# A change to a kernel

A Trainium2 kernel in Tile. Each change is traced through the code before it is run; then its result is given, and at the end why.

## The inputs

From the reference program:

~~~python
D_MODEL = 2048
BATCH = 1
SEQ = 256
DEPTH = 1
HEAD_DIM = 128
N_HEADS_SB = 8
N_HEADS_DSA = 8
N_IDX_HEADS = 16
IDX_DIM = 64
TOPK_MAX = 256
D_FF = 5632
CONV_WIDTH = 3
N_BUCKETS = 32
MAX_DISTANCE = 128
Q_BLOCK = 128
EPS = 1e-6
W_SB = N_HEADS_SB * HEAD_DIM
W_DSA = N_HEADS_DSA * HEAD_DIM
IN_SIZES = (W_SB, W_SB, W_SB, W_DSA, W_DSA, W_DSA,
            N_IDX_HEADS * IDX_DIM, IDX_DIM, N_IDX_HEADS, D_MODEL, D_MODEL)
P_IN = 3 * W_SB + 3 * W_DSA + N_IDX_HEADS * IDX_DIM + IDX_DIM + N_IDX_HEADS + 2 * D_MODEL
N_MIXERS = 3
GLA_HEADS = 4
GLA_DK = D_MODEL // 2
GLA_DV = D_MODEL
GLA_HK = GLA_DK // GLA_HEADS
GLA_HV = GLA_DV // GLA_HEADS
GLA_RANK = 16
GLA_TAU = 16.0
GLA_CHUNK = 64
GLA_IN = 2 * GLA_DK + 2 * GLA_DV + GLA_RANK
POOL_WINDOWS = (2, 4, 8, 16)
POOL_GROUPS = 4
POOL_GW = D_MODEL // POOL_GROUPS
DIFF_HEADS = 8
DIFF_HD = D_MODEL // DIFF_HEADS // 2
DIFF_VD = 2 * DIFF_HD
REL_BUCKETS = 32
REL_MAX_DIST = 128
N_GLA = (DEPTH + 2) // N_MIXERS
def setup_inputs(seed=0):
    out = dict(first_inputs(seed))
    for name, value in second_inputs(seed + 1).items():
        if name != "x":
            out[name + "_2"] = value
    return out
def setup_inputs(seed=0):
    import zlib
    import numpy as np
    out = dict(_drawn_inputs(seed))
    spreads = {}
    factors = {'b_ada': 3.927, 'conv_b': 8.0, 'gla_b_a_2': 3.24, 'gla_g_norm_2': 6.832}
    for name, (base, spread) in spreads.items():
        noise = np.random.default_rng([zlib.crc32(name.encode()), seed]).standard_normal(out[name].shape)
        drawn = base * np.exp(spread * noise) if base else spread * noise
        out[name] = __import__('jax').numpy.asarray(drawn.astype(out[name].dtype))
    for name, factor in factors.items():
        out[name] = (out[name] * factor).astype(out[name].dtype)
    return out
~~~

## The kernel

This version passes the check below. Parts that the changes do not touch are left out, as marked.

~~~python
from collections import deque
from contextlib import ExitStack
import numpy as np
import concourse.bass as bass
import concourse.tile as tile
from concourse import mybir
from concourse._compat import with_exitstack
F32 = mybir.dt.float32
F32R = mybir.dt.float32r
I32 = mybir.dt.int32
AF = mybir.ActivationFunctionType
ALU = mybir.AluOpType
P = 128
S = 256
D = 2048
KD = D // P
FF = 5632
KF = FF // P
NH = 8
NIX = 16
TOPK = 64
EPS = 1e-6
NEG = -1e30
QSCALE = 128.0 ** -0.5
N_SLOTS = 65
LEVELS = (128, 64, 32, 16, 8, 4, 2, 1)
class Core:
    def __init__(self, ctx, tc, ap):
        self.tc, self.nc, self.ap = tc, tc.nc, ap
        self.wp = ctx.enter_context(tc.tile_pool(name="wp", bufs=3))
        self.cp = ctx.enter_context(tc.tile_pool(name="cp", bufs=1))
        self.sp = ctx.enter_context(tc.tile_pool(name="sp", bufs=3))
        self.ar = ctx.enter_context(tc.tile_pool(name="ar", bufs=1))
        self.dp = ctx.enter_context(tc.tile_pool(name="dp", bufs=1, space=bass.MemoryType.DRAM))
        self.ps = ctx.enter_context(tc.tile_pool(name="ps", bufs=4, space=bass.MemoryType.PSUM))
        self.slots = deque(range(N_SLOTS))
        self.held = {}
        self.bg = deque()
        self.modq = deque()
        self.rate = self.credit = 0.0
        self.mark = None
        self.dso, self.sbo = [None] * NH, [None] * NH
    def alloc(self, dt=F32):
        i = self.slots.popleft()
        t = self.ar.tile([P, 512], dt, name=f"slot{i}", tag=f"slot{i}", bufs=1)
        self.held[id(t)] = (i, t)
        return t
    def big(self, dt=F32):
        return self.ar.tile([P, 2048], dt, name="big", tag="big", bufs=1)
    def free(self, *ts):
        for t in ts:
            self.slots.append(self.held.pop(id(t))[0])
    def scr(self, n):
        if n <= S:
            return self.sp.tile([P, S], F32, name="t1", tag="t1", bufs=7)
        return self.sp.tile([P, 512], F32, name="t2", tag="t2", bufs=4)[:, :n]
    def acc(self):
        return self.ps.tile([P, 2, S], F32, name="acc", tag="acc", bufs=4)
    def misc(self):
        return self.ps.tile([P, 512], F32, name="misc", tag="misc", bufs=4)
    def pump(self, n=1):
        for _ in range(n):
            if self.bg:
                self.bg.popleft()()
    def drain(self):
        while self.bg:
            self.bg.popleft()()
    def weights(self, src, n):
        nc = self.nc
        with self.tc.high_priority(offset=120):
            raw = self.wp.tile([P, 1024], F32, name="raw", tag="raw", bufs=8)
            nc.sync.dma_start(raw[:, :n], src)
            hi = self.wp.tile([P, 1024], F32R, name="hi", tag="hi", bufs=3)
            lo = self.wp.tile([P, 1024], F32R, name="lo", tag="lo", bufs=3)
            self.mark = nc.scalar.copy(hi[:, :n], raw[:, :n])
            nc.vector.tensor_sub(lo[:, :n], raw[:, :n], hi[:, :n])
        self.credit += self.rate
        if self.credit >= 1.0:
            self.credit -= 1.0
            self.mod_step()
        return hi, lo
    def dense_b(self, src, kt, hs, evac, pump=0):
        nc = self.nc
        acc = self.acc()
        k = 0
        while k < kt:
            kn = min(8, kt - k)
            hi, lo = self.weights(src[:, k * P:(k + kn) * P], kn * P)
            for j in range(kn):
                w = slice(j * P, (j + 1) * P)
                x = hs[k + j]
                nc.tensor.matmul(acc, hi[:, w], x, start=(k + j == 0), stop=False, skip_group_check=True)
                nc.tensor.matmul(acc[:, 1], lo[:, w], x[:, 0], start=False, stop=(k + j == kt - 1),
                                 skip_group_check=True)
            k += kn
            self.pump(pump)
        evac(acc)
    def mm3(self, out, hi, lo, x, first, last):
        nc = self.nc
        mm = dict(skip_group_check=True)
        nc.tensor.matmul(out, hi, x[:, 0], start=first, stop=False, **mm)
        nc.tensor.matmul(out, hi, x[:, 1], start=False, stop=False, **mm)
        nc.tensor.matmul(out, lo, x[:, 0], start=False, stop=last, **mm)
    def dense_3(self, src, kt, hs, evac, pump=0):
        acc = self.acc()[:, 0]
        for k in range(0, kt, 8):
            hi, lo = self.weights(src[:, k * P:(k + 8) * P], 1024)
            for j in range(8):
                w = slice(j * P, (j + 1) * P)
                self.mm3(acc, hi[:, w], lo[:, w], hs[k + j], k + j == 0, k + j == kt - 1)
            self.pump(pump)
        evac(acc)
    def dense_wide(self, src, kt, hs, evacs, pump=0):
        nc = self.nc
        nn = len(evacs)
        kn = 8 // nn
        accs = [self.acc() for _ in evacs]
        for k0 in range(0, kt, kn):
# ... lines 119 to 127 left out
        for acc, evac in zip(accs, evacs):
            evac(acc)
    def dense_a(self, src, hs, evac, pump=0):
        nc = self.nc
        a2 = (self.acc(), self.acc())
        for kp in range(KD // 2):
            hi, lo = self.weights(src[:, kp * 1024:(kp + 1) * 1024], 1024)
            for j in range(2):
                k = 2 * kp + j
                w = slice(j * 512, (j + 1) * 512)
                for t in range(2):
                    tt = slice(t * P, (t + 1) * P)
                    o = a2[t].rearrange("p a b -> p (a b)")
                    nc.tensor.matmul(o, hs[k][:, 0, tt], hi[:, w], start=(k == 0), stop=False)
# ... lines 142 to 145 left out
        for t in range(2):
            evac(t, a2[t].rearrange("p a b -> p (a b)"))
    def evac_sum(self, out, acc, r=None, scale=1.0):
        nc = self.nc
        t = self.scr(256)
        nc.scalar.copy(t, acc[:, 1])
        nc.vector.tensor_add(out, acc[:, 0], t)
        if r is not None:
            nc.vector.scalar_tensor_tensor(out, out, scale, r, op0=ALU.mult, op1=ALU.mult)
    def put_split(self, dst, src):
        nc = self.nc
        nc.scalar.copy(dst[:, :S], src)
        nc.vector.tensor_sub(dst[:, S:], src, dst[:, :S])
    @staticmethod
    def hl(slot):
        return slot.rearrange("p (a b) -> p a b", a=2)
    def mod_col(self, ci, j):
        nc = self.nc
        n = ci * KD + j
        m = self.mod[ci][:, j:j + 1]
        for hf in range(2):
            c = slice(hf * 1024, (hf + 1) * 1024)
            raw = self.wp.tile([P, 1024], F32, name="raw", tag="raw", bufs=8)
            nc.sync.dma_start(raw, self.ap["w_ada"][n, :, c])
            init = m if hf else self.vec["b_ada"][:, n:n + 1]
            nc.vector.tensor_tensor_reduce(out=raw, in0=raw, in1=self.c_act[:, c], scale=1.0, scalar=init,
                                           op0=ALU.mult, op1=ALU.add, accum_out=m)
    def mod_step(self, n=1):
        for _ in range(n):
            if self.modq:
                self.mod_col(*self.modq.popleft())
    def stat_begin(self, two=False):
        self.st = self.alloc()
        self.st_two, self.st_n = two, 0
    def stat_add(self, x, k, g=None):
        nc = self.nc
        w = 512 if self.st_two else S
        self.sq = dst = self.st if self.st_n == 0 else self.scr(w)
        nc.scalar.activation(dst[:, :S], x, AF.Square)
        if self.st_two:
            nc.scalar.activation(dst[:, S:], x, AF.Square, scale=g[:, k:k + 1])
        if 0 < self.st_n < KD - 1:
            nc.vector.tensor_add(self.st[:, :w], self.st[:, :w], dst[:, :w])
        self.st_n += 1
        if self.st_n == KD - 2 and self.mark is not None:
            with self.tc.issue_after(self.mark.ins):
                nc.scalar.activation(self.warm, self.eps, AF.Sqrt)
    def rstd(self, out, ms, dim):
        nc = self.nc
        nc.scalar.activation(out, ms, AF.Sqrt, bias=self.eps, scale=1.0 / dim)
        nc.vector.reciprocal(out, out)
    def spread(self, out, col):
        nc = self.nc
        m = self.misc()
        dg = self.scr(256)
        for t in range(2):
            c = slice(t * P, (t + 1) * P)
            nc.vector.tensor_scalar_mul(dg[:, c], self.ident, col[:, t:t + 1])
        nc.tensor.matmul(m[:, :S], self.ones, dg, start=True, stop=True)
        nc.scalar.copy(out, m[:, :S])
    def stat_end(self):
        nc = self.nc
        m = self.misc()
        nq = 4 if self.st_two else 2
        for i, st in enumerate((self.st, self.sq)):
            for q in range(nq):
                nc.tensor.matmul(m[:, q:q + 1], st[:, q * P:(q + 1) * P], self.ones[:, 0:1],
                                 start=(i == 0 and q == 0), stop=(i == 1 and q == nq - 1), skip_group_check=True)
        self.free(self.st)
        self.rt = self.sp.tile([P, 4], F32, name="rt", tag="rt", bufs=2)
        rt = self.rt
        self.rstd(rt[:, :2], m[:, :2], D)
        self.rs = self.alloc()
        r1, r2 = self.rs[:, :S], self.rs[:, S:]
        if not self.st_two:
            self.spread(r1, rt[:, :2])
            return r1
        nc.vector.tensor_mul(rt[:, 2:4], rt[:, :2], rt[:, :2])
        nc.vector.tensor_mul(rt[:, 2:4], rt[:, 2:4], m[:, 2:4])
        self.rstd(rt[:, 2:4], rt[:, 2:4], D)
        nc.vector.tensor_mul(rt[:, 2:4], rt[:, 2:4], rt[:, :2])
        self.spread(r2, rt[:, 2:4])
        self.spread(r1, rt[:, :2])
        return r1, r2
    def h_mod(self, x, k, rstd, g, sh):
        nc = self.nc
        u, v = self.scr(256), self.scr(256)
        gc, sc = g[:, k:k + 1], sh[:, k:k + 1]
        nc.vector.tensor_mul(u, x, rstd)
        s = self.alloc(F32R)
        nc.scalar.activation(s[:, :S], u, AF.Identity, bias=sc, scale=gc)
        nc.vector.tensor_scalar(v, u, gc, sc, op0=ALU.mult, op1=ALU.add)
        nc.vector.tensor_sub(s[:, S:], v, s[:, :S])
        return s
    def h_scaled(self, x, gc):
        nc = self.nc
        s = self.alloc(F32R)
        nc.scalar.activation(s[:, :S], x, AF.Copy, scale=gc)
        nc.vector.scalar_tensor_tensor(s[:, S:], x, gc, s[:, :S], op0=ALU.mult, op1=ALU.subtract)
        return s
    def setup(self):
        nc, ap = self.nc, self.ap
        self.ones = self.cp.tile([P, P], F32, name="ones")
        nc.vector.memset(self.ones, 1.0)
        self.eps = self.cp.tile([P, 1], F32, name="eps")
        nc.vector.memset(self.eps, EPS)
        self.warm = self.cp.tile([P, 1], F32, name="warm")
        self.mod = [self.cp.tile([P, KD], F32, name=f"mod{i}") for i in range(6)]
        self.c_act = self.big()
        nc.sync.dma_start(self.c_act[0:1, :], ap["c"])
        for i in range(4):
            c = slice(i * 512, (i + 1) * 512)
            m = self.misc()
            nc.tensor.matmul(m, self.ones[0:1, :], self.c_act[0:1, c], start=True, stop=True)
            nc.scalar.activation(self.c_act[:, c], m, AF.Silu)
        self.vec = {}
        off = 0
        nv = sum(w for _, w in VECS)
        vt = self.cp.tile([P, nv], F32, name="vecs")
        nc.sync.dma_start(vt, ap["vecs"])
        for n, w in VECS:
            self.vec[n] = vt[:, off:off + w]
            off += w
    def load_consts(self):
        nc, ap = self.nc, self.ap
        cst = self.cp.tile([P, 512], F32, name="cst")
        nc.sync.dma_start(cst, ap["cst"])
        self.ident, self.tri, self.u2, self.ut = cst[:, :128], cst[:, 128:256], cst[:, 256:512], cst[:, 256:384]
    def rel_bias(self):
        nc, ap = self.nc, self.ap
        oh = self.alloc()
        nc.sync.dma_start(oh[:32, :383], ap["onehot"])
        rb = self.cp.tile([32, NH], F32, name="rb")
        nc.sync.dma_start(rb, ap["rel_bias"])
        g = self.dp.tile([NH, P, 383], F32, name="skew")
        self.bias = [self.alloc() for _ in range(4)]
        def rows():
            m = self.misc()
            nc.tensor.matmul(m[:NH, :383], rb, oh[:32, :383], start=True, stop=True)
            e = self.scr(384)
            nc.scalar.copy(e[:NH, :383], m[:NH, :383])
            nc.sync.dma_start(g, e[:NH, :383].unsqueeze(1).broadcast_to([NH, P, 383]))
            self.free(oh)
        def head(h):
            src = g[h].rearrange("p q -> (p q)")[127:127 + P * 382].rearrange("(p q) -> p q", q=382)[:, :S]
            nc.sync.dma_start(self.bias[h // 2][:, (h % 2) * S:(h % 2 + 1) * S], src)
        return [rows] + [lambda h=h: head(h) for h in range(NH)]
    def ix_prepare(self, kw, qix):
        nc = self.nc
        self.qix, self.kw = qix, kw
        self.kdup = self.alloc()
        nc.sync.dma_start(self.kdup[64:128, :S], kw[0:64, :S])
        m = self.misc()
        self.wix = self.cp.tile([P, 2, NIX], F32, name="wix")
        for t in range(2):
            nc.tensor.transpose(m[:, t * P:(t + 1) * P], kw[:, t * P:(t + 1) * P], self.ident)
        nc.scalar.mul(self.wix, m[:, :256].rearrange("p (a b) -> p a b", a=2)[:, :, 64:64 + NIX], NIX ** -0.5)
        self.score = self.alloc()
    def ix_head(self, h):
        nc = self.nc
        lo = (h % 2) * 64
        pr = slice(lo, lo + 64)
        q = self.qix[h // 4][pr, ((h // 2) % 2) * S:((h // 2) % 2 + 1) * S]
        k = self.kdup[pr, :S] if lo else self.kw[pr, :S]
        m = self.misc()
        nc.tensor.matmul(m[:, :256], q[:, P:], k, start=True, stop=True)
        nc.tensor.matmul(m[:, 256:384], q[:, :P], k[:, :P], start=True, stop=True)
        r = self.scr(384)
        nc.scalar.activation(r, m[:, :384], AF.Relu, scale=64 ** -0.5)
        for t, c in ((1, slice(0, 256)), (0, slice(256, 384))):
            w = self.wix[:, t, h:h + 1]
# ... lines 317 to 321 left out
    def ix_fill(self):
        self.nc.vector.tensor_add(self.score[:, :384], self.score[:, :384], self.cneg[:, :384])
        self.free(*self.qix, self.kw, self.kdup)
    def ix_round(self, i):
        nc = self.nc
        for c in (slice(0, 256), slice(256, 384)):
            m8 = self.sp.tile([P, 8], F32, name="m8", tag="m8", bufs=4)
            nc.vector.max(m8, self.score[:, c])
            nc.vector.match_replace(self.score[:, c], m8, self.score[:, c], -3e38)
    def ix_select(self):
        nc = self.nc
        nc.vector.tensor_scalar(self.score[:, :384], self.score[:, :384], -2e38, NEG, op0=ALU.is_gt, op1=ALU.mult)
        nc.vector.tensor_add(self.score[:, :384], self.score[:, :384], self.cneg[:, :384])
        self.free(self.cneg)
    def ds_head(self, h):
# ... lines 337 to 339 left out
        st = {}
        def logits():
# ... lines 342 to 348 left out
            mx = self.sp.tile([P, 4], F32, name="mx", tag="mx", bufs=4)
# ... lines 350 to 378 left out
    def sb_group(self, heads):
        nc = self.nc
        st = {}
        def scores(h):
            q, k = self.sbqk[h][:, :S], self.sbqk[h][:, S:]
            m = self.misc()
            nc.tensor.matmul(m[:, :256], k[:, :P], q, start=True, stop=False, skip_group_check=True)
            nc.tensor.matmul(m[:, 256:384], k[:, P:], q[:, P:], start=False, stop=False, skip_group_check=True)
            e = self.scr(384)
            nc.scalar.activation(e, m[:, :384], AF.Abs)
            nc.scalar.activation(e, e, AF.Exp, scale=-1.0)
            st[h] = [m, e]
        def keep(h):
            m, e = st[h]
            nc.scalar.activation(e, e, AF.Ln, bias=1.0)
            nc.vector.scalar_tensor_tensor(e, m[:, :384], 0.0, e, op0=ALU.max, op1=ALU.add)
            nc.vector.tensor_mul(e, e, self.sbm[:, :384])
            mm = dict(start=False, skip_group_check=True)
            nc.tensor.matmul(m[:, :256], self.tri, e[:, :256], stop=False, **mm)
            nc.tensor.matmul(m[:, 128:256], self.ones, e[:, 256:384], stop=False, **mm)
            nc.tensor.matmul(m[:, 256:384], self.tri, e[:, 256:384], stop=True, **mm)
            nc.vector.tensor_add(e, m[:, :384], self.sbneg[:, :384])
        def apply(h):
            m, e = st[h]
            nc.scalar.activation(e, e, AF.Exp)
            o = self.misc()
            c = slice((h % 4) * P, (h % 4 + 1) * P)
            nc.tensor.matmul(o[:, :256], self.sbv[h // 4][0][:, c], e[:, :256], start=True, stop=False,
                             skip_group_check=True)
            nc.tensor.matmul(o[:, 128:256], self.sbv[h // 4][1][:, c], e[:, 256:384], start=False, stop=True,
                             skip_group_check=True)
            self.free(self.sbqk[h])
            self.sbo[h] = self.alloc(F32R)
            self.put_split(self.sbo[h], o[:, :S])
        return ([lambda h=h: scores(h) for h in heads] + [lambda h=h: keep(h) for h in heads]
                + [lambda h=h: apply(h) for h in heads])
    def mixer(self):
        nc, ap = self.nc, self.ap
        self.setup()
        xs = [self.alloc() for _ in range(KD // 2)]
        xv = [xs[k // 2][:, (k % 2) * S:(k % 2 + 1) * S] for k in range(KD)]
        for k in range(KD // 2):
            nc.sync.dma_start(xs[k], ap["x"][k])
        self.load_consts()
        sh1, g1 = self.mod[0], self.mod[1]
        def mods(k):
            self.mod_col(1, k)
            self.mod_col(0, k)
            nc.vector.scalar_tensor_tensor(g1[:, k:k + 1], g1[:, k:k + 1], 1.0, self.vec["g_mix"][:, k:k + 1],
                                           op0=ALU.add, op1=ALU.mult)
        with self.tc.high_priority(offset=400):
            sq = [self.alloc() for _ in xs]
            for j, x in enumerate(xs):
                nc.scalar.activation(sq[j], x, AF.Square)
            for n in (4, 2, 1):
                for j in range(n):
                    nc.vector.tensor_add(sq[j], sq[2 * j] if n < 4 else sq[j], sq[2 * j + 1] if n < 4 else sq[j + 4])
            m = self.misc()
            for q in range(4):
                nc.tensor.matmul(m[:, q % 2:q % 2 + 1], sq[0][:, q * P:(q + 1) * P], self.ones[:, 0:1],
                                 start=(q == 0), stop=(q == 3), skip_group_check=True)
            self.free(*sq)
            rt = self.sp.tile([P, 4], F32, name="rt", tag="rt", bufs=2)
            self.rstd(rt[:, :2], m[:, :2], D)
            self.rs = self.alloc()
            r = self.rs[:, :S]
            self.spread(r, rt)
        mods(0)
        kw = self.alloc()
        qix = [self.alloc() for _ in range(4)]
        self.dsqk = [self.alloc() for _ in range(NH)]
        self.sbqk = [self.alloc() for _ in range(NH)]
        dst = [(kw[:, :S], 1.0)] + [(qix[j // 2][:, (j % 2) * S:(j % 2 + 1) * S], 1.0) for j in range(8)]
        for qk in (self.dsqk, self.sbqk):
            for h in range(NH):
                dst += [(qk[h][:, :S], QSCALE), (qk[h][:, S:], 1.0)]
        gates = [self.alloc() for _ in range(7)]
        dst += [(g[:, S:], 1.0) for g in gates]
        hss, hs = [], []
        def grow():
            k = len(hss)
            if k:
                mods(k)
            hss.append(self.h_mod(xv[k], k, r, g1, sh1))
            hs.append(self.hl(hss[-1]))
        def batch(b, k0, k1, ahead):
            banks = [self.acc().rearrange("p a b -> p (a b)") for _ in range(4)] + [self.misc() for _ in range(4)]
            for k in range(k0, k1):
                for _ in range(min(ahead(k), KD - len(hss))):
                    grow()
                for half in range(2):
                    hi, lo = self.weights(ap["w_in_k"][b, k, :, half * 1024:(half + 1) * 1024], 1024)
                    for j in range(8):
                        n = half * 8 + j
                        w = slice(j * P, (j + 1) * P)
                        self.mm3(banks[n // 2][:, (n % 2) * S:(n % 2 + 1) * S], hi[:, w], lo[:, w], hs[k],
                                 k == k0 and n % 2 == 0, k == k1 - 1)
            for n in range(KD):
                o, sc = dst[b * KD + n]
                a = banks[n // 2][:, (n % 2) * S:(n % 2 + 1) * S]
                if k0 == 0:
                    nc.scalar.mul(o, a, sc)
                else:
                    nc.vector.scalar_tensor_tensor(o, a, sc, o, op0=ALU.mult, op1=ALU.add)
        KA = 7
        batch(0, 0, KA, lambda k: 1)
        batch(1, 0, KA, lambda k: k % 2)
        batch(2, 0, KA, lambda k: k % 2)
        batch(0, KA, KD, lambda k: (k - KA + 1) % 2)
        with self.tc.issue_after(self.mark.ins):
            nc.scalar.preload_act_table_set("natural_log_exp_and_others")
        self.rate = 0.36
        self.modq.extend((ci, j) for ci in (2, 4, 3, 5) for j in range(KD))
        batch(1, KA, KD, lambda k: 0)
        batch(2, KA, KD, lambda k: 0)
        self.free(self.rs, *xs)
        n_b = [0]
        def nxt():
            n_b[0] += 1
            return ap["w_in_b"][n_b[0] - 1]
        def to(o, sc=1.0):
            return lambda a: nc.scalar.mul(o, a, sc)
        self.cneg = self.alloc()
        nc.sync.dma_start(self.cneg[:, :384], ap["masks"][0])
        self.bg.append(lambda: self.ix_prepare(kw, qix))
        self.bg.extend([lambda h=h: self.ix_head(h) for h in range(NIX)])
        self.bg.append(self.ix_fill)
        self.bg.extend([lambda i=i: self.ix_round(i) for i in range(TOPK // 8)])
        self.bg.append(self.ix_select)
        self.bg.extend(self.rel_bias())
        def values(i0, pump):
            out = []
            for g in range(2):
                v = [self.alloc(), self.alloc()]
                self.dense_a(ap["w_in_a"][i0 + g], hs, lambda t, a: nc.scalar.copy(v[t], a), pump)
                out.append(v)
            return out
        self.dsv = values(0, 2)
        for h in range(NH):
            self.bg.extend(self.ds_head(h))
        self.sbm, self.sbneg = self.alloc(), self.alloc()
        nc.sync.dma_start(self.sbm[:, :384], ap["masks"][1])
        nc.sync.dma_start(self.sbneg[:, :384], ap["masks"][2])
        self.sbv = values(2, 2)
        for g in range(4):
            self.bg.extend(self.sb_group((2 * g, 2 * g + 1)))
        gates += [self.alloc() for _ in range(9)]
        for n in range(7, 2 * KD):
            o = gates[n % KD][:, S:] if n < KD else gates[n % KD][:, :S]
            self.dense_3(nxt(), KD, hs, to(o), 1)
        self.drain()
        for v in self.dsv + self.sbv:
            self.free(*v)
        self.free(self.score, *self.bias, self.sbm, self.sbneg, *hss)
        osb = [self.hl(s) for s in self.sbo]
        ods = [self.hl(s) for s in self.dso]
        for n in range(KD):
            g = gates[n][:, S:]
            def gated(a):
                with self.tc.issue_after(self.mark.ins):
                    nc.scalar.activation(g, g, AF.Tanh, scale=0.5)
                nc.vector.scalar_tensor_tensor(g, g, 1.0, a, op0=ALU.add, op1=ALU.mult)
            self.dense_3(ap["w_o_dsa"][n], NH, ods, gated)
        self.rate = 0.0
        ms = []
        for n in range(KD):
            g, g2 = gates[n][:, :S], gates[n][:, S:]
            def merge(a):
                with self.tc.issue_after(self.mark.ins):
                    nc.scalar.activation(g, g, AF.Tanh, scale=0.5)
                nc.vector.scalar_tensor_tensor(g, g, 1.0, a, op0=ALU.add, op1=ALU.mult)
                nc.vector.tensor_add(g, g, g2)
                ms.append(self.h_scaled(g, 0.5))
            self.dense_3(ap["w_o_sb"][n], NH, osb, merge)
            self.free(gates[n])
        self.free(*self.sbo, *self.dso)
        xs = [self.alloc() for _ in range(KD // 2)]
        xv = [xs[k // 2][:, (k % 2) * S:(k % 2 + 1) * S] for k in range(KD)]
        for k in range(KD // 2):
            nc.sync.dma_start(xs[k], ap["x"][k])
        self.rate = 0.2 if len(self.modq) > KD else 0.0
        self.stat_begin()
        mh = [self.hl(s) for s in ms]
        for n in range(KD):
            if n < KD - 1:
                self.dense_b(ap["w_out"][n], KD, mh, lambda a: self.residual(xv, n, a, self.mod[2]))
                self.stat_add(xv[n], n)
                continue
            def last(a):
                with self.tc.high_priority(offset=600):
                    nc.vector.scalar_tensor_tensor(xv[n], a, self.mod[2][:, n:n + 1], xv[n], op0=ALU.mult,
                                                   op1=ALU.add)
                    self.stat_add(xv[n], n)
            self.dense_3(ap["w_out"][n], KD, mh, last)
        self.free(*ms)
        return xs, xv
    def residual(self, xv, n, acc, g=None):
        nc = self.nc
        t = self.scr(256)
        if g is None:
            nc.scalar.copy(t, acc[:, 1])
            nc.vector.tensor_add(xv[n], xv[n], acc[:, 0])
        else:
            gc = g[:, n:n + 1]
            nc.scalar.activation(t, acc[:, 1], AF.Copy, scale=gc)
            nc.vector.scalar_tensor_tensor(xv[n], acc[:, 0], gc, xv[n], op0=ALU.mult, op1=ALU.add)
        nc.vector.tensor_add(xv[n], xv[n], t)
    def hidden(self, j):
        if j < KF - 4:
            return self.alloc(F32R)
        i = j - (KF - 4)
        if i == 0:
            self.tail = self.big(F32R)
        return self.tail[:, i * 512:(i + 1) * 512]
    def ffn(self, xs, xv):
        nc, ap = self.nc, self.ap
        while len(self.modq) > KD:
            self.mod_step()
        self.rate = KD / (4.0 * (KF - 6))
        sh2, g2, gt2 = self.mod[3], self.mod[4], self.mod[5]
        nc.vector.scalar_tensor_tensor(g2, g2, 1.0, self.vec["g_ffn"], op0=ALU.add, op1=ALU.mult)
        r = self.stat_end()
        hss = [self.h_mod(xv[k], k, r, g2, sh2) for k in range(KD)]
        self.free(self.rs)
        hs = [self.hl(s) for s in hss]
        cw, cb = self.vec["conv_w"], self.vec["conv_b"]
        hid = []
        def unit(j):
            t = self.scr(512)
            a, y = t[:, :S], t[:, S:]
            def gate(acc):
                self.evac_sum(a, acc)
                nc.vector.tensor_scalar(y, a, cw[:, 2 * KF + j:2 * KF + j + 1], cb[:, j:j + 1], op0=ALU.mult,
                                        op1=ALU.add)
                for d in (1, 2):
                    w = cw[:, (2 - d) * KF + j:(2 - d) * KF + j + 1]
                    nc.vector.scalar_tensor_tensor(y[:, d:], a[:, :S - d], w, y[:, d:], op0=ALU.mult, op1=ALU.add)
                nc.scalar.activation(y, y, AF.Silu)
            def up(acc):
                self.evac_sum(a, acc)
                nc.vector.tensor_mul(a, a, y)
                s = self.hidden(j)
                self.put_split(s, a)
                hid.append(s)
            return [gate, up]
        self.dense_wide(ap["w_gu1_k"], KD, hs, unit(0) + unit(1))
        for j in range(2, KF):
            for i, ev in enumerate(unit(j)):
                self.dense_b(ap["w_gu1"][2 * (j - 2) + i], KD, hs, ev)
        self.free(*hss)
        hh = [self.hl(s) for s in hid]
        gf, gn = self.vec["g_final"], self.vec["norm_g"]
        g3 = self.cp.tile([P, KD], F32, name="g3")
        nc.vector.tensor_mul(g3, gf, gn[:, :KD])
        self.stat_begin(two=True)
        self.hss = []
        for n in range(KD):
            self.dense_b(ap["w_down"][n], KF, hh, lambda a: self.residual(xv, n, a, gt2))
            self.hss.append(self.h_scaled(xv[n], g3[:, n:n + 1]))
            self.stat_add(xv[n], n, gf)
        self.free(*hid[:KF - 4])
    def gla(self, xs, xv):
        nc, ap = self.nc, self.ap
        r1, r = self.stat_end()
        gf = self.vec["g_final"]
        rt = self.rt
        hss = self.hss
# ... lines 646 to 648 left out
        def alr_out(a):
            self.evac_sum(alr[:, :S], a, r)
            nc.vector.memset(alr[32:33, :S], 1.0)
            for k in range(KD):
                nc.vector.scalar_tensor_tensor(xv[k], xv[k], gf[:, k:k + 1], r1, op0=ALU.mult, op1=ALU.mult)
# ... lines 654 to 662 left out
        def decay_abs(i, t):
            m = self.misc()
            nc.tensor.matmul(m, alr[:33, t * P:(t + 1) * P], wa2[i][:33], start=True, stop=True)
            e = la[i][t]
            nc.scalar.activation(e, m, AF.Abs)
            nc.scalar.activation(e, e, AF.Exp, scale=-1.0)
            hold.append((m, e))
        def decay_log():
            for m, e in hold:
                nc.scalar.activation(e, e, AF.Ln, bias=1.0)
                nc.vector.scalar_tensor_tensor(e, m, 0.0, e, op0=ALU.min, op1=ALU.subtract)
            self.free(alr, *wa2)
        def cums(h):
            m = self.misc()
            for d in range(2):
                o = m[:, d * S:(d + 1) * S]
                i, c = h // 2, slice((h % 2) * 256 + d * P, (h % 2) * 256 + (d + 1) * P)
                nc.tensor.matmul(o, la[i][0][:, c], self.u2, start=(d == 0), stop=False, skip_group_check=True)
                nc.tensor.matmul(o[:, P:], la[i][1][:, c], self.ut, start=False, stop=(d == 1),
                                 skip_group_check=True)
            nc.scalar.mul(bt[h], m, 1.0 / 16.0)
        self.bg.extend([lambda i=i, t=t: decay_abs(i, t) for i in range(2) for t in range(2)])
        self.bg.append(decay_log)
        self.bg.extend([lambda h=h: cums(h) for h in range(4)])
        gm = self.cp.tile([P, 7 * 64], I32, name="gm")
# ... lines 688 to 693 left out
        def diag(h):
            m = self.misc()
            for i in range(2):
                for d in range(2):
                    c = slice(d * S + i * P, d * S + (i + 1) * P)
                    nc.tensor.matmul(m[:, i * P:(i + 1) * P], ks[h][:, c], qs[h][:, c],
                                     start=(i == 0 and d == 0), stop=(i == 1 and d == 1), skip_group_check=True)
            for i in range(2):
                nc.vector.tensor_mul(att[h][:, 2 * i * P:(2 * i + 1) * P], m[:, i * P:(i + 1) * P], self.ident)
# ... lines 703 to 705 left out
            def vw(s):
                return s.rearrange("p (n two m) -> p n two m", two=2, m=sz)
# ... lines 708 to 755 left out
        gno = self.cp.tile([P, 4], F32, name="gno")
        nc.vector.tensor_scalar_mul(gno, self.vec["gla_g"], 0.5)
        on = [self.alloc() for _ in range(8)]
        def out_head(h):
# ... lines 760 to 776 left out
            ro = self.sp.tile([P, 2], F32, name="ro", tag="ro", bufs=2)
# ... lines 778 to 785 left out
        self.bg.extend([lambda h=h: out_head(h) for h in range(4)])
        oss = []
        def silu(u, a):
            t = self.scr(256)
            self.evac_sum(u, a, r)
            nc.scalar.activation(t, u, AF.Tanh, scale=0.5)
            nc.vector.scalar_tensor_tensor(u, t, 1.0, u, op0=ALU.add, op1=ALU.mult)
        def gated(n, u):
            nc.vector.tensor_mul(u, u, on[n // 2][:, (n % 2) * S:(n % 2 + 1) * S])
            s = self.alloc(F32R)
            self.put_split(s, u)
            oss.append(s)
        def both(n, a):
            u = self.scr(256)
            silu(u, a)
            gated(n, u)
        early = [self.alloc(), self.alloc()]
        ev = [early[n // 2][:, (n % 2) * S:(n % 2 + 1) * S] for n in range(4)]
        for n in range(4):
            self.dense_b(wb[17 + n], KD, hs, lambda a: silu(ev[n], a), 1)
        self.drain()
        for n in range(4):
            gated(n, ev[n])
        self.free(*early)
        for n in range(4, KD):
            self.dense_b(wb[17 + n], KD, hs, lambda a: both(n, a))
        self.free(*on, *att, *hss, self.rs)
        for v in vs:
            self.free(*v)
        oh = [self.hl(s) for s in oss]
        self.stat_begin()
        self.hss = []
        gn = self.vec["norm_g"]
        for n in range(KD):
            self.dense_b(ap["gla_w_out"][n], KD, oh, lambda a: self.residual(xv, n, a))
            self.hss.append(self.h_scaled(xv[n], gn[:, KD + n:KD + n + 1]))
            self.stat_add(xv[n], n)
        self.free(*oss)
    def swiglu(self, xs, xv):
        nc, ap = self.nc, self.ap
        r = self.stat_end()
        hss = self.hss
        hs = [self.hl(s) for s in hss]
        hid = []
        for j in range(KF):
            a_ = self.scr(512)
            a, y = a_[:, :S], a_[:, S:]
            def gate(acc):
                self.evac_sum(y, acc, r)
                nc.scalar.activation(y, y, AF.Silu)
                nc.vector.tensor_mul(y, y, r)
            self.dense_b(ap["w_gu"][2 * j], KD, hs, gate)
            def up(acc):
                self.evac_sum(a, acc)
                nc.vector.tensor_mul(a, a, y)
                s = self.hidden(j)
                self.put_split(s, a)
                hid.append(s)
            self.dense_b(ap["w_gu"][2 * j + 1], KD, hs, up)
        self.free(*hss, self.rs)
        hh = [self.hl(s) for s in hid]
        for n in range(KD):
            def out(a):
                self.residual(xv, n, a)
                nc.sync.dma_start(ap["out"][n], xv[n])
            self.dense_b(ap["w_dn"][n], KF, hh, out)
        self.free(*hid[:KF - 4])
VECS = [("b_ada", 6 * KD), ("g_mix", KD), ("g_ffn", KD), ("g_final", KD), ("norm_g", 2 * KD), ("conv_w", 3 * KF),
        ("conv_b", KF), ("gla_g", 4)]
@with_exitstack
def tile_blocks(ctx: ExitStack, tc: tile.TileContext, ap):
    core = Core(ctx, tc, ap)
    xs, xv = core.mixer()
    core.ffn(xs, xv)
    core.gla(xs, xv)
    core.swiglu(xs, xv)
def _btiles(w):
    k, n = w.shape
    return np.ascontiguousarray(w.reshape(k // P, P, n // P, P).transpose(2, 1, 0, 3)).reshape(n // P, P, k)
def _atiles(w):
    k, n = w.shape
    return np.ascontiguousarray(w.reshape(k // P, P, n // 512, 512).transpose(2, 1, 0, 3)).reshape(n // 512, P, -1)
def _cols(v):
    v = np.asarray(v, np.float32).reshape(-1)
    return v.reshape(-1, P).T
def _bucket(n):
    n = np.maximum(n, 0)
    nf = np.maximum(n, 1).astype(np.float32)
    large = 16 + (np.log(nf / np.float32(16)) / np.float32(np.log(8.0)) * np.float32(16)).astype(np.int32)
    return np.where(n < 16, n, np.minimum(large, 31))
# ... lines 876 to 881 left out
    ones = np.ones((P, P), f)
# ... lines 883 to 903 left out
    def pairs(a, b):
        return np.stack([a.reshape(D, -1, P), b.reshape(D, -1, P)], 2).reshape(D, -1)
    def heads(a, b, m):
        return np.stack([a.reshape(D, -1, m), b.reshape(D, -1, m)], 2).reshape(D, -1)
# ... lines 908 to 910 left out
    vecs = {"b_ada": f["b_ada"][0], "g_mix": f["g_mix"][0], "g_ffn": f["g_ffn"][0], "g_final": f["g_final"],
            "norm_g": f["norm_g_2"][0], "conv_w": f["conv_w"][0], "conv_b": f["conv_b"][0],
            "gla_g": f["gla_g_norm_2"][0]}
# ... lines 914 to 935 left out
def kernel(**inputs):
# ... lines 937 to 941 left out
    for n, a in lay.items():
        a = np.ascontiguousarray(a)
        arrays["in_" + n] = a
        ap[n] = nc.dram_tensor("in_" + n, a.shape, mybir.dt.from_np(a.dtype), kind="ExternalInput").ap()
    ap["out"] = nc.dram_tensor("out_y", (KD, P, S), F32, kind="ExternalOutput").ap()
# ... lines 947 to 952 left out
~~~

## The check

Each version is built for the chip and then run in the instruction-level simulator with its race detector on. The run must end, and the outputs must be finite and agree with the reference within bounds. A version can fail by a data race, a semaphore race, a deadlock, NaN or inf, wrong values, a read of memory that it has not written, or a refusal by the build. The simulator fills memory that was never written with NaN and refuses most reads of bytes that still belong to an earlier tile. Tile gives a tile its slot at its first write; tiles of one tag take their slots in the order in which the code first writes them, while other ready work may be reordered; a deadlock over slots is found when the kernel is built. The race detector takes semaphore waits and drains, with what follows from them, as order. Queue order serves between TensorE's matmuls and transposes, except in the row-tile case below; on another engine it does not order a compute instruction's write after an earlier compute instruction's read, whatever the distance. It also counts as data races, when nothing orders them, two engines on one PSUM bank and 32-partition quadrant, reads included; two matmuls from different row tiles of one tiling mode into one bank and quadrant; and two Pool instructions in which different Q7 cores both read or both write the same 16 partitions, the cores being counted from each operand's start partition. A wait on an engine's compute instruction covers its earlier compute instructions. Most reads of SBUF or PSUM bytes last written under another tensor's name are refused, padding included.

## Change 1, to the kernel above

~~~diff
--- before.py
+++ after.py
@@ -37,6 +37,7 @@
         self.held = {}
         self.bg = deque()
         self.modq = deque()
+        self.colq = deque()
         self.rate = self.credit = 0.0
         self.mark = None
         self.dso, self.sbo = [None] * NH, [None] * NH
@@ -65,19 +66,21 @@
     def drain(self):
         while self.bg:
             self.bg.popleft()()
+    def raw(self):
+        return self.wp.tile([P, 1024], F32, name="raw", tag="raw", bufs=9)
     def weights(self, src, n):
         nc = self.nc
         with self.tc.high_priority(offset=120):
-            raw = self.wp.tile([P, 1024], F32, name="raw", tag="raw", bufs=8)
+            raw = self.raw()
             nc.sync.dma_start(raw[:, :n], src)
             hi = self.wp.tile([P, 1024], F32R, name="hi", tag="hi", bufs=3)
             lo = self.wp.tile([P, 1024], F32R, name="lo", tag="lo", bufs=3)
             self.mark = nc.scalar.copy(hi[:, :n], raw[:, :n])
             nc.vector.tensor_sub(lo[:, :n], raw[:, :n], hi[:, :n])
-        self.credit += self.rate
+        self.credit += self.rate; self.NW = getattr(self,"NW",0)+1
         if self.credit >= 1.0:
             self.credit -= 1.0
-            self.mod_step()
+            print("W",self.NW,len(self.modq)); self.mod_step()
         return hi, lo
     def dense_b(self, src, kt, hs, evac, pump=0):
         nc = self.nc
@@ -159,21 +162,30 @@
     @staticmethod
     def hl(slot):
         return slot.rearrange("p (a b) -> p a b", a=2)
-    def mod_col(self, ci, j):
-        nc = self.nc
+    def mod_fetch(self, offset=120):
+        if not self.modq:
+            return
+        ci, j = self.modq.popleft()
+        raws = []
+        with self.tc.high_priority(offset=offset):
+            for hf in range(2):
+                raws.append(self.raw())
+                self.nc.sync.dma_start(raws[-1], self.ap["w_ada"][ci * KD + j, :, hf * 1024:(hf + 1) * 1024])
+        self.colq.append((ci, j, raws))
+    def mod_reduce(self):
+        nc = self.nc
+        ci, j, raws = self.colq.popleft()
         n = ci * KD + j
         m = self.mod[ci][:, j:j + 1]
-        for hf in range(2):
-            c = slice(hf * 1024, (hf + 1) * 1024)
-            raw = self.wp.tile([P, 1024], F32, name="raw", tag="raw", bufs=8)
-            nc.sync.dma_start(raw, self.ap["w_ada"][n, :, c])
+        for hf, raw in enumerate(raws):
             init = m if hf else self.vec["b_ada"][:, n:n + 1]
-            nc.vector.tensor_tensor_reduce(out=raw, in0=raw, in1=self.c_act[:, c], scale=1.0, scalar=init,
-                                           op0=ALU.mult, op1=ALU.add, accum_out=m)
-    def mod_step(self, n=1):
-        for _ in range(n):
-            if self.modq:
-                self.mod_col(*self.modq.popleft())
+            nc.vector.tensor_tensor_reduce(out=raw, in0=raw, in1=self.c_act[:, hf * 1024:(hf + 1) * 1024], scale=1.0,
+                                           scalar=init, op0=ALU.mult, op1=ALU.add, accum_out=m)
+        return ci, j
+    def mod_step(self):
+        if self.colq:
+            self.mod_reduce()
+        self.mod_fetch()
     def stat_begin(self, two=False):
         self.st = self.alloc()
         self.st_two, self.st_n = two, 0
@@ -203,23 +215,27 @@
             nc.vector.tensor_scalar_mul(dg[:, c], self.ident, col[:, t:t + 1])
         nc.tensor.matmul(m[:, :S], self.ones, dg, start=True, stop=True)
         nc.scalar.copy(out, m[:, :S])
+    def token_sums(self, out, parts):
+        for i, st in enumerate(parts):
+            self.nc.tensor.matmul(out, self.ones, st, start=(i == 0), stop=(i == len(parts) - 1))
     def stat_end(self):
         nc = self.nc
         m = self.misc()
-        nq = 4 if self.st_two else 2
+        self.rs = self.alloc()
+        r1, r2 = self.rs[:, :S], self.rs[:, S:]
+        if not self.st_two:
+            self.token_sums(m[:, :S], (self.st[:, :S], self.sq[:, :S]))
+            self.free(self.st)
+            self.rstd(r1, m[:, :S], D)
+            return r1
         for i, st in enumerate((self.st, self.sq)):
-            for q in range(nq):
+            for q in range(4):
                 nc.tensor.matmul(m[:, q:q + 1], st[:, q * P:(q + 1) * P], self.ones[:, 0:1],
-                                 start=(i == 0 and q == 0), stop=(i == 1 and q == nq - 1), skip_group_check=True)
+                                 start=(i == 0 and q == 0), stop=(i == 1 and q == 3), skip_group_check=True)
         self.free(self.st)
         self.rt = self.sp.tile([P, 4], F32, name="rt", tag="rt", bufs=2)
         rt = self.rt
         self.rstd(rt[:, :2], m[:, :2], D)
-        self.rs = self.alloc()
-        r1, r2 = self.rs[:, :S], self.rs[:, S:]
-        if not self.st_two:
-            self.spread(r1, rt[:, :2])
-            return r1
         nc.vector.tensor_mul(rt[:, 2:4], rt[:, :2], rt[:, :2])
         nc.vector.tensor_mul(rt[:, 2:4], rt[:, 2:4], m[:, 2:4])
         self.rstd(rt[:, 2:4], rt[:, 2:4], D)
@@ -252,19 +268,13 @@
         self.warm = self.cp.tile([P, 1], F32, name="warm")
         self.mod = [self.cp.tile([P, KD], F32, name=f"mod{i}") for i in range(6)]
         self.c_act = self.big()
+        nc.scalar.preload_act_table_set("silu_and_others")
         nc.sync.dma_start(self.c_act[0:1, :], ap["c"])
-        for i in range(4):
-            c = slice(i * 512, (i + 1) * 512)
-            m = self.misc()
-            nc.tensor.matmul(m, self.ones[0:1, :], self.c_act[0:1, c], start=True, stop=True)
-            nc.scalar.activation(self.c_act[:, c], m, AF.Silu)
         self.vec = {}
         off = 0
-        nv = sum(w for _, w in VECS)
-        vt = self.cp.tile([P, nv], F32, name="vecs")
-        nc.sync.dma_start(vt, ap["vecs"])
+        self.vt = self.cp.tile([P, sum(w for _, w in VECS)], F32, name="vecs")
         for n, w in VECS:
-            self.vec[n] = vt[:, off:off + w]
+            self.vec[n] = self.vt[:, off:off + w]
             off += w
     def load_consts(self):
         nc, ap = self.nc, self.ap
@@ -277,17 +287,23 @@
         nc.sync.dma_start(oh[:32, :383], ap["onehot"])
         rb = self.cp.tile([32, NH], F32, name="rb")
         nc.sync.dma_start(rb, ap["rel_bias"])
-        g = self.dp.tile([NH, P, 383], F32, name="skew")
+        RP = P // NH
+        g = self.dp.tile([P, NH, 383], F32, name="skew")
+        rows_of = g.rearrange("p c q -> (p c q)")
         self.bias = [self.alloc() for _ in range(4)]
         def rows():
+            rep = self.scr(256)[:, :P]
+            nc.vector.tensor_copy(rep[:32, :].rearrange("p (h r) -> p h r", h=NH),
+                                  rb.unsqueeze(2).broadcast_to([32, NH, RP]))
             m = self.misc()
-            nc.tensor.matmul(m[:NH, :383], rb, oh[:32, :383], start=True, stop=True)
+            nc.tensor.matmul(m[:, :383], rep[:32, :], oh[:32, :383], start=True, stop=True)
             e = self.scr(384)
-            nc.scalar.copy(e[:NH, :383], m[:NH, :383])
-            nc.sync.dma_start(g, e[:NH, :383].unsqueeze(1).broadcast_to([NH, P, 383]))
+            nc.scalar.copy(e[:, :383], m[:, :383])
+            nc.sync.dma_start(g, e[:, :383].unsqueeze(1).broadcast_to([P, NH, 383]))
             self.free(oh)
         def head(h):
-            src = g[h].rearrange("p q -> (p q)")[127:127 + P * 382].rearrange("(p q) -> p q", q=382)[:, :S]
+            at = h * P * 383 + 127
+            src = rows_of[at:at + P * 382].rearrange("(p q) -> p q", q=382)[:, :S]
             nc.sync.dma_start(self.bias[h // 2][:, (h % 2) * S:(h % 2 + 1) * S], src)
         return [rows] + [lambda h=h: head(h) for h in range(NH)]
     def ix_prepare(self, kw, qix):
@@ -419,31 +435,25 @@
         xv = [xs[k // 2][:, (k % 2) * S:(k % 2 + 1) * S] for k in range(KD)]
         for k in range(KD // 2):
             nc.sync.dma_start(xs[k], ap["x"][k])
-        self.load_consts()
+        nc.sync.dma_start(self.vt, ap["vecs"])
         sh1, g1 = self.mod[0], self.mod[1]
-        def mods(k):
-            self.mod_col(1, k)
-            self.mod_col(0, k)
-            nc.vector.scalar_tensor_tensor(g1[:, k:k + 1], g1[:, k:k + 1], 1.0, self.vec["g_mix"][:, k:k + 1],
-                                           op0=ALU.add, op1=ALU.mult)
-        with self.tc.high_priority(offset=400):
-            sq = [self.alloc() for _ in xs]
-            for j, x in enumerate(xs):
-                nc.scalar.activation(sq[j], x, AF.Square)
-            for n in (4, 2, 1):
-                for j in range(n):
-                    nc.vector.tensor_add(sq[j], sq[2 * j] if n < 4 else sq[j], sq[2 * j + 1] if n < 4 else sq[j + 4])
+        self.modq.extend((ci, k) for k in range(KD) for ci in (1, 0))
+        self.mod_fetch(0)
+        self.mod_fetch(0)
+        sq = [self.alloc() for _ in xs]
+        for j, x in enumerate(xs):
+            nc.scalar.activation(sq[j], x, AF.Square)
+        for i in range(4):
+            c = slice(i * 512, (i + 1) * 512)
             m = self.misc()
-            for q in range(4):
-                nc.tensor.matmul(m[:, q % 2:q % 2 + 1], sq[0][:, q * P:(q + 1) * P], self.ones[:, 0:1],
-                                 start=(q == 0), stop=(q == 3), skip_group_check=True)
-            self.free(*sq)
-            rt = self.sp.tile([P, 4], F32, name="rt", tag="rt", bufs=2)
-            self.rstd(rt[:, :2], m[:, :2], D)
-            self.rs = self.alloc()
-            r = self.rs[:, :S]
-            self.spread(r, rt)
-        mods(0)
+            nc.tensor.matmul(m, self.ones[0:1, :], self.c_act[0:1, c], start=True, stop=True)
+            nc.scalar.activation(self.c_act[:, c], m, AF.Silu)
+        m = self.misc()
+        self.token_sums(m[:, :S], [s[:, h * S:(h + 1) * S] for s in sq for h in range(2)])
+        self.free(*sq)
+        self.rs = self.alloc()
+        r = self.rs[:, :S]
+        self.rstd(r, m[:, :S], D)
         kw = self.alloc()
         qix = [self.alloc() for _ in range(4)]
         self.dsqk = [self.alloc() for _ in range(NH)]
@@ -455,17 +465,19 @@
         gates = [self.alloc() for _ in range(7)]
         dst += [(g[:, S:], 1.0) for g in gates]
         hss, hs = [], []
-        def grow():
-            k = len(hss)
-            if k:
-                mods(k)
+        def column():
+            ci, k = self.mod_reduce()
+            if ci:
+                nc.vector.scalar_tensor_tensor(g1[:, k:k + 1], g1[:, k:k + 1], 1.0, self.vec["g_mix"][:, k:k + 1],
+                                               op0=ALU.add, op1=ALU.mult)
+                return
             hss.append(self.h_mod(xv[k], k, r, g1, sh1))
             hs.append(self.hl(hss[-1]))
-        def batch(b, k0, k1, ahead):
+        def batch(b, k0, k1):
             banks = [self.acc().rearrange("p a b -> p (a b)") for _ in range(4)] + [self.misc() for _ in range(4)]
             for k in range(k0, k1):
-                for _ in range(min(ahead(k), KD - len(hss))):
-                    grow()
+                while len(hss) <= k:
+                    column()
                 for half in range(2):
                     hi, lo = self.weights(ap["w_in_k"][b, k, :, half * 1024:(half + 1) * 1024], 1024)
                     for j in range(8):
@@ -473,6 +485,10 @@
                         w = slice(j * P, (j + 1) * P)
                         self.mm3(banks[n // 2][:, (n % 2) * S:(n % 2 + 1) * S], hi[:, w], lo[:, w], hs[k],
                                  k == k0 and n % 2 == 0, k == k1 - 1)
+                    if half == 0:
+                        self.mod_fetch()
+                if len(hss) < KD:
+                    column()
             for n in range(KD):
                 o, sc = dst[b * KD + n]
                 a = banks[n // 2][:, (n % 2) * S:(n % 2 + 1) * S]
@@ -480,17 +496,19 @@
                     nc.scalar.mul(o, a, sc)
                 else:
                     nc.vector.scalar_tensor_tensor(o, a, sc, o, op0=ALU.mult, op1=ALU.add)
-        KA = 7
-        batch(0, 0, KA, lambda k: 1)
-        batch(1, 0, KA, lambda k: k % 2)
-        batch(2, 0, KA, lambda k: k % 2)
-        batch(0, KA, KD, lambda k: (k - KA + 1) % 2)
+        self.mod_fetch()
+        self.mod_fetch()
+        for k0, k1 in ((0, 2), (2, 7)):
+            for b in range(3):
+                batch(b, k0, k1)
+        batch(0, 7, KD)
         with self.tc.issue_after(self.mark.ins):
             nc.scalar.preload_act_table_set("natural_log_exp_and_others")
-        self.rate = 0.36
+        self.load_consts()
+        self.rate = 0.27
         self.modq.extend((ci, j) for ci in (2, 4, 3, 5) for j in range(KD))
-        batch(1, KA, KD, lambda k: 0)
-        batch(2, KA, KD, lambda k: 0)
+        batch(1, 7, KD)
+        batch(2, 7, KD)
         self.free(self.rs, *xs)
         n_b = [0]
         def nxt():
@@ -539,7 +557,6 @@
                     nc.scalar.activation(g, g, AF.Tanh, scale=0.5)
                 nc.vector.scalar_tensor_tensor(g, g, 1.0, a, op0=ALU.add, op1=ALU.mult)
             self.dense_3(ap["w_o_dsa"][n], NH, ods, gated)
-        self.rate = 0.0
         ms = []
         for n in range(KD):
             g, g2 = gates[n][:, :S], gates[n][:, S:]
@@ -556,8 +573,8 @@
         xv = [xs[k // 2][:, (k % 2) * S:(k % 2 + 1) * S] for k in range(KD)]
         for k in range(KD // 2):
             nc.sync.dma_start(xs[k], ap["x"][k])
-        self.rate = 0.2 if len(self.modq) > KD else 0.0
-        self.stat_begin()
+        self.rate = 0.27 if len(self.modq) > KD else 0.0
+        print("stat",self.NW,len(self.modq)); self.stat_begin()
         mh = [self.hl(s) for s in ms]
         for n in range(KD):
             if n < KD - 1:
@@ -593,11 +610,11 @@
     def ffn(self, xs, xv):
         nc, ap = self.nc, self.ap
         while len(self.modq) > KD:
-            self.mod_step()
+            print("W",self.NW,len(self.modq)); self.mod_step()
         self.rate = KD / (4.0 * (KF - 6))
         sh2, g2, gt2 = self.mod[3], self.mod[4], self.mod[5]
         nc.vector.scalar_tensor_tensor(g2, g2, 1.0, self.vec["g_ffn"], op0=ALU.add, op1=ALU.mult)
-        r = self.stat_end()
+        print("end",self.NW); r = self.stat_end()
         hss = [self.h_mod(xv[k], k, r, g2, sh2) for k in range(KD)]
         self.free(self.rs)
         hs = [self.hl(s) for s in hss]
@@ -813,7 +830,7 @@
         for v in vs:
             self.free(*v)
         oh = [self.hl(s) for s in oss]
-        self.stat_begin()
+        print("stat",self.NW,len(self.modq)); self.stat_begin()
         self.hss = []
         gn = self.vec["norm_g"]
         for n in range(KD):
@@ -823,7 +840,7 @@
         self.free(*oss)
     def swiglu(self, xs, xv):
         nc, ap = self.nc, self.ap
-        r = self.stat_end()
+        print("end",self.NW); r = self.stat_end()
         hss = self.hss
         hs = [self.hl(s) for s in hss]
         hid = []
~~~

### Trace

1. Hunks in order.
   - `__init__`: adds the queue `colq`.
   - `raw()`: tag `raw` goes from 8 to 9 bufs of 4 KiB. `weights` uses it, counts `NW` and prints.
   - `mod_col` becomes `mod_fetch` (two raw tiles, two DMAs, append to `colq`) and `mod_reduce` (pop `colq`, two reduces into `mod[ci][:, j]`). `mod_step` reduces one column, then fetches one.
   - `token_sums`, `stat_end`: matmul with `ones` into 256 columns of a misc bank, one-sided case.
   - `setup`: table preload; the Silu loop and the `vecs` load move to `mixer`.
   - `rel_bias`: DRAM tile `[P, NH, 383]`, with `rb` repeated 16 times per head.
   - `mixer`: queue of 32 columns for ci 1 and 0, `column()`, new `batch`, order (0,2), (2,7), (7,16), `load_consts` later, rate 0.27, no zeroing before `w_o_sb`.
   - `ffn`, `gla`, `swiglu`: prints.

2. Does the first queue ever run dry or read ahead? Four columns are fetched before the first batch: (1,0), (0,0), (1,1), (0,1), which is 8 raw tiles of 9. In the first batch, k=0 reduces two, fetches one, reduces one; k=1 reduces one to reach two `hss`, fetches one, reduces one. That leaves 6 fetched and 5 reduced. The next two batches fetch and reduce one per k: 10 fetched, 9 reduced, 4 `hss`.

3. Second round. In `batch(0, 2, 7)`, at k=6 there are 14 fetched, 13 reduced and 6 `hss`. `while len(hss) <= k` takes the 14th, giving 7 `hss`; the fetch and `column()` make 15 and 15. Two more batches make 25 and 25 (12 `hss`). `batch(0, 7, KD)` reaches 32 and 32 at k=13, with 16 `hss`. The pop never meets an empty queue, and `g1[:, k]` is finished before `h_mod` reads it, because ci=1 precedes ci=0. This phase is sound.

4. `token_sums`: `ones` is [128,128] and each operand [128,256], so every output row holds the token's sum. `rstd` reads fp32 PSUM on ScalarE into `r1`, and the reciprocal is in SBUF. In the first use, 16 operands (8 `sq` slots, two halves) replace the add tree. `self.st` is freed after its matmuls are traced. Legal.

5. `rel_bias`: output row p = 16h + r carries head h. DRAM row 8p + c then runs from 128h to 128h + 127, matching `at = h * P * 383 + 127`. The last element read stays inside the tensor. `ident` from the moved `load_consts` is first needed by `ix_prepare`, which is traced later. `vt` is loaded before the first `b_ada` read. The Silu loop reads row 0 of `c_act` after its DMA and precedes every reduce. These close.

6. Second queue: `self.modq.extend((ci, j) for ci in (2, 4, 3, 5) ...)` adds 64 columns. `batch(1, 7, KD)` and `batch(2, 7, KD)` still execute `if half == 0: self.mod_fetch()`, with no condition on `hss`, while `if len(hss) < KD: column()` is now false. So 18 columns are fetched with no matching reduce. Is the surplus ever worked off?

7. Weight loads from there to the end of `w_o_sb`: batches 36, four `dense_a` at 8 each 32, 25 `dense_3` at 2 each 50, `w_o_dsa` 16, `w_o_sb` 16. That totals 150. At 0.27 the credit is 40.5, hence 40 `mod_step` calls. Each one reduces one and fetches one, since a fetch already precedes the first step. Fetched: 18 + 40 = 58. Reduced: 40. `modq` holds 6 and `colq` 18.

8. Reduced are ci=2 (16), ci=4 (16) and (3,0) to (3,7). Waiting in `colq` are (3,8) to (3,15) and (5,0) to (5,9). Then `self.rate = 0.27 if len(self.modq) > KD else 0.0` gives 0, since 6 is not above 16. No step occurs in `w_out`. In `ffn`, `while len(self.modq) > KD` is false at once; it counts the fetch queue and ignores `colq`.

9. `hss = [self.h_mod(xv[k], k, r, g2, sh2) ...]` then reads `sh2[:, 8:16]`, which is `mod[3]`, columns 8 to 15, before any traced write of them. The writes come only in `mod_step` calls inside `ffn`'s weight loads. On its own this would be a read of memory that it has not written, through the activation's `bias=sc`.

10. Can the kernel be built that far? A surplus of raw tiles by itself need not block: a reduce traced later but with its data present is other ready work and may go early. That holds for ci=2, ci=4 and (3,0) to (3,7), whose destinations have no earlier reader.

11. It does not hold for (3,8) to (3,15). The reduce writing `mod[3][:, 8:9]` is traced after `h_mod` reads that column, so it is ordered after that read. That `h_mod` needs `r` from `stat_end`, hence every `w_out` product and every weight tile before it.

12. Slots: (3,8) is the 41st column fetched. The batches account for 27 fetches (18 + 9 steps), so it comes at step 23, about weight load 86, inside the `dense_3` loop. Columns (3,8) to (3,11) pin 8 raw slots. The first half of (3,12), at step 27 around load 100, takes the ninth.

13. The second half of (3,12) then has no slot, and first writes of one tag go in code order, so every later `weights` raw tile stands behind it. The tiles that hold slots are released only by reduces waiting for `h_mod`; `h_mod` waits for the 50 or so remaining loads and all of `w_out`. The cycle is closed: raw slot, weight load, `stat_end`, `h_mod`, reduce, raw slot. Scheduling around it is impossible, since (3,8) to (3,15) alone need 16 slots of 9.

14. Remaining place: `c_act` shares tag `big` with the tail in `hidden`, and some ci=5 reduces would be traced after the tail's first write. It lies beyond the cycle above and need not be decided. The names given to `preload_act_table_set` cannot be checked; the Trainium skill does not give the builder's accepted strings beyond set names such as `natural_log_exp_and_others`.

15. Weighing: the unreduced `sh2` columns are certain. They would show as a read of unwritten memory in a run, but the same late writes pin all nine raw slots, and a slot deadlock is found at build, before any run. The forecast is a deadlock, with a read of unwritten memory the next candidate should the builder not order those writes after the reads.

Verdict before the run: it deadlocks (chance of passing: 3 in 100).

### Result

The version deadlocked.

~~~text
DeadlockException: Deadlock detected!
Tile slot45_7776 (needed by I-7784, InstDMACopy from kernel.py::575) is waiting for a slot of tag 'slot45' (without tag= or offset=, a tile's tag is its name) of pool 'ar' (bufs=1); all of that tag's slots are held by slot45_212.
Tile slot46_7777 (needed by I-7785, InstDMACopy from kernel.py::575) is waiting for a slot of tag 'slot46' (without tag= or offset=, a tile's tag is its name) of pool 'ar' (bufs=1); all of that tag's slots are held by slot46_288.
Tile slot47_7778 (needed by I-7786, InstDMACopy from kernel.py::575) is waiting for a slot of tag 'slot47' (without tag= or offset=, a tile's tag is its name) of pool 'ar' (bufs=1); all of that tag's slots are held by slot47_452.
Tile slot48_7779 (needed by I-7787, InstDMACopy from kernel.py::575) is waiting for a slot of tag 'slot48' (without tag= or offset=, a tile's tag is its name) of pool 'ar' (bufs=1); all of that tag's slots are held by slot48_616.
Tile slot49_7780 (needed by I-7788, InstDMACopy from kernel.py::575) is waiting for a slot of tag 'slot49' (without tag= or offset=, a tile's tag is its name) of pool 'ar' (bufs=1); all of that tag's slots are held by slot49_780.
Tile slot50_7781 (needed by I-7789, InstDMACopy from kernel.py::575) is waiting for a slot of tag 'slot50' (without tag= or offset=, a tile's tag is its name) of pool 'ar' (bufs=1); all of that tag's slots are held by slot50_920.
Tile slot51_7782 (needed by I-7790, InstDMACopy from kernel.py::575) is waiting for a slot of tag 'slot51' (without tag= or offset=, a tile's tag is its name) of pool 'ar' (bufs=1); all of that tag's slots are held by slot51_996.
Tile raw_5905 (needed by I-5906, InstDMACopy from kernel.py::173) is waiting for a slot of tag 'raw' (without tag= or offset=, a tile's tag is its name) of pool 'wp' (bufs=9); all of that tag's slots are held by raw_5332, raw_5334, raw_5472, raw_5474, raw_5628, raw_5630, raw_5784, raw_5786, raw_5903.
[cut]
~~~

## Trying a fix

Steps 6 and 11 to 13 found this: raw_5905 is the second half of (3,12); its nine holders are four columns' pairs plus raw_5903. The slot45 to slot51 lines follow from the stalled loads. The message is cut. Step 8's ffn loop ignores colq; it is mended too.

~~~diff
--- before.py
+++ after.py
@@ -486,5 +486,5 @@
                         self.mm3(banks[n // 2][:, (n % 2) * S:(n % 2 + 1) * S], hi[:, w], lo[:, w], hs[k],
                                  k == k0 and n % 2 == 0, k == k1 - 1)
-                    if half == 0:
+                    if half == 0 and len(hss) < KD:
                         self.mod_fetch()
                 if len(hss) < KD:
@@ -610,5 +610,5 @@
     def ffn(self, xs, xv):
         nc, ap = self.nc, self.ap
-        while len(self.modq) > KD:
+        while len(self.modq) + len(self.colq) > KD:
             print("W",self.NW,len(self.modq)); self.mod_step()
         self.rate = KD / (4.0 * (KF - 6))
~~~

Fetches now stop with the last h_mod, so one column at most waits. The 150 loads give 40 steps, leaving modq at 24; w_out's 32 loads raise that to 49, with 48 columns reduced before h_mod. The last ci=5 reduce falls near FFN load 151, before the tail's first write after load 164. Remaining risk: faults behind the deadlock, in the new table name, bias layout or SBUF total. A pass is likely. Chance of passing: 80 in 100.

The patched version passed the check.

The run confirms that the patched version builds and passes the check; it was not run on a chip. The patch cures the fault: the `self.mod_fetch()` line in `batch` no longer takes columns of the second queue. Fetching as such does not stop with the last `h_mod`, as the try puts it: `mod_step` still fetches, but each of its calls after the first on the second queue reduces one column before it fetches one. It gives up only those early fetches. The `while` hunk was not tested alone and is idle here: 15 in `modq` and 1 in `colq` do not exceed 16. The `self.rate = 0.27 if len(self.modq) > KD else 0.0` line still ignores `colq`.

## Why change 1 failed

The deciding rule is stated with the check: first writes of one tag go in code order, so each later weight tile queues behind the raw tile that has no slot. The reduces that would release a slot wait for an earlier read of their column, and that read needs those weights. Before the change `mod_col` traced each reduce directly after its own fetch, so no column stayed pending across other loads.

On a chip. The build stops while the instructions are being ordered, so no program exists and nothing reaches a chip.

The trace in hindsight. The forecast was right, by the real cause. Steps 12 and 13 decided it: eight pinned slots, a ninth for a first half, and a second half without a slot.

The recount agrees: 36 + 32 + 50 + 16 + 16 = 150 loads; column 41 comes at step 23, load 86; 18 columns wait.

The result settles step 10's question: the kernel cannot be built that far. Step 9's unwritten `sh2` columns were not run. The patched version lacks that fault: 182 loads through `w_out` give 49 steps and 48 reduces, covering ci 2, 4 and 3. Step 14's `c_act` doubt stays open for the failing version; in the patched version the last reduce is traced before the tail's first write. The try's 164 counts eight loads in `dense_wide`, whose loop body is left out; the 156 printed `dense_b` loads before that write already exceed 151. Its doubt about the table-set names is settled: the patched version passes with both `preload_act_table_set` calls unchanged.

To carry over. When a load-and-use routine is split into a fetch queue and a reduce queue over one buffer tag, count fetches minus reduces through every phase, including those where the consumer has stopped. Then check whether a pending reduce must wait for work that itself needs that tag.
